# A change to a kernel

A Trainium2 kernel in raw Bass. Each change is traced through the code before it is run; then its result is given, and at the end why.

## The inputs

From the reference program:

~~~python
D_MODEL = 1024
BATCH = 1
SEQ = 512
DEPTH = 1
CHUNK = 64
D_MIX = D_MODEL
D_GMLP = D_MIX // 2
GMLP_GROUPS = 4
GMLP_GROUP_DIM = D_GMLP // GMLP_GROUPS
GMLP_BLOCK = 128
D_SB = D_MIX - D_GMLP
SB_HEADS = 8
SB_HEAD_DIM = D_SB // SB_HEADS
SB_QBLOCK = 128
N_EXPERTS = 64
TOP_K = 8
N_GROUPS = 8
TOPK_GROUPS = 4
D_EXPERT = D_MODEL // 4
D_SHARED = D_EXPERT
ROUTED_SCALE = 2.5
EPS = 1e-6
D_IN = 2 * D_GMLP + 3 * D_SB
kernel_name = 'hybrid_gmlp_stickbreak_moe_block'
_drawn_inputs = setup_inputs
def setup_inputs(seed: int = 0) -> dict:
    key = jax.random.key(seed)
    ks = jax.random.split(key, 24)
    n = lambda k, shape, s: jax.random.normal(k, shape, jnp.float32) * s
    L, D, E, F = DEPTH, D_MODEL, N_EXPERTS, D_EXPERT
    return {
        'x': n(ks[0], (BATCH, SEQ, D), 1.0),
        'c': n(ks[1], (BATCH, D), 1.0),
        'w_ada': n(ks[2], (L, D, 6 * D), 0.5 * D ** -0.5),
        'b_ada': n(ks[3], (L, 6 * D), 0.02),
        'g_pre_mix': 1.0 + n(ks[4], (L, D), 0.02),
        'w_in': n(ks[5], (L, D, D_IN), D ** -0.5),
        'ln_sgu_g': 1.0 + n(ks[6], (L, D_GMLP), 0.02),
        'ln_sgu_b': n(ks[7], (L, D_GMLP), 0.02),
        'w_spatial': n(ks[8], (L, GMLP_GROUPS, GMLP_BLOCK, GMLP_BLOCK), GMLP_BLOCK ** -0.5),
        'b_spatial': 1.0 + n(ks[9], (L, GMLP_GROUPS, GMLP_BLOCK), 0.1),
        'g_branch': 1.0 + n(ks[10], (L, D_MIX), 0.02),
        'w_out': n(ks[11], (L, D_MIX, D), D_MIX ** -0.5),
        'g_post_mix': 1.0 + n(ks[12], (L, D), 0.02),
        'g_pre_ffn': 1.0 + n(ks[13], (L, D), 0.02),
        'w_router': n(ks[14], (L, D, E), D ** -0.5),
        'router_bias': n(ks[15], (L, E), 0.01),
        'w_gate': n(ks[16], (L, E, D, F), D ** -0.5),
        'w_up': n(ks[17], (L, E, D, F), D ** -0.5),
        'w_down': n(ks[18], (L, E, F, D), F ** -0.5),
        'ws_gate': n(ks[19], (L, D, D_SHARED), D ** -0.5),
        'ws_up': n(ks[20], (L, D, D_SHARED), D ** -0.5),
        'ws_down': n(ks[21], (L, D_SHARED, D), D_SHARED ** -0.5),
        'g_post_ffn': 1.0 + n(ks[22], (L, D), 0.02),
    }
def setup_inputs(seed=0):
    import zlib
    import numpy as np
    out = dict(_drawn_inputs(seed))
    spreads = {}
    factors = {'g_pre_mix': 3.143,
     'ln_sgu_g': 6.824,
     'ln_sgu_b': 7.047,
     'g_branch': 4.027,
     'g_post_mix': 3.784,
     'g_post_ffn': 8.0}
    for name, (base, spread) in spreads.items():
        noise = np.random.default_rng([zlib.crc32(name.encode()), seed]).standard_normal(out[name].shape)
        drawn = base * np.exp(spread * noise) if base else spread * noise
        out[name] = __import__('jax').numpy.asarray(drawn.astype(out[name].dtype))
    for name, factor in factors.items():
        out[name] = (out[name] * factor).astype(out[name].dtype)
    return out
~~~

## The kernel

This version passes the check below. Parts that the changes do not touch are left out, as marked.

~~~python
from contextlib import ExitStack
import concourse.bass as bass
from concourse import mybir
F32 = mybir.dt.float32
F32R = mybir.dt.float32r
BF16 = mybir.dt.bfloat16
I32 = mybir.dt.int32
U32 = mybir.dt.uint32
ALU = mybir.AluOpType
ACT = mybir.ActivationFunctionType
AX_X = mybir.AxisListType.X
P = 128
D = 1024
T = 512
TT = T // P
KD = D // P
DG = 512
GROUPS = 4
HEADS = 8
HD = 64
CHUNK = 64
E = 64
TOPK = 8
EG = 8
EPG = E // EG
TOPG = 4
F = 256
KF = F // P
SCALE_ROUTED = 2.5
EPS = 1e-6
NEG = -1.0e30
CAP = 40.0
BANK = 512
OVER = TOPK * T // P
COLS = E + OVER + 2
VC = 6
BIG_ROW = 1 << 17
POOL_K = 2
def block_kernel(nc, x, c, w_ada, b_ada, g_pre_mix, w_in, ln_sgu_g, ln_sgu_b, w_spatial, b_spatial,
                 g_branch, w_out, g_post_mix, g_pre_ffn, w_router, router_bias, w_gate, w_up,
                 w_down, ws_gate, ws_up, ws_down, g_post_ffn, out):
    with ExitStack() as ctx:
        def sem(name):
            return ctx.enter_context(nc.semaphore(name))
        base = 16512
        def at(name, shape, dt, off):
            return nc.alloc_sbuf_tensor_at(name, shape, dt, offset=base + off)
        KB = 1024
# ... lines 49 to 54 left out
        grow = at("grow", [P, D], F32, 24 * KB)
        lng = at("lng", [P, DG], F32, 28 * KB)
        lnb = at("lnb", [P, DG], F32, 30 * KB)
        win3 = at("win3", [P, KD, 512], F32, 32 * KB)
        win012 = at("win012", [P, 3, KD, 512], F32, 48 * KB)
        h1t = at("h1t", [P, KD, T], F32, 96 * KB)
        mixt = at("mixt", [P, KD, T], F32, 96 * KB)
        qt = at("qt", [P, 4, T], F32, 112 * KB)
        kt = at("kt", [P, 4, T], F32, 120 * KB)
        h2t = at("h2t", [P, KD, T], F32, 120 * KB)
        vv = at("vv", [P, TT, 512], F32, 128 * KB)
        wsd = at("wsd", [P, KF, D], F32, 40 * KB)
        ga1 = at("ga1", [P, D], F32, 136 * KB)
        a2 = at("a2", [P, D], F32, 140 * KB)
        wo = at("wo", [P, KD, D], F32, 48 * KB)
        ta = at("ta", [P, 1280], F32, 80 * KB)
        sp_sb = at("sp_sb", [P, 2, 1280], F32, 85 * KB)
        wsgu = at("wsgu", [P, 2, KD, F], F32, 80 * KB)
        xs = at("xs", [P, TT, D], F32, 144 * KB)
        z1 = at("z1", [P, TT, KD, P], F32, 160 * KB)
        u_sb = at("u_sb", [P, TT, DG], F32, 160 * KB)
        v_sb = at("v_sb", [P, TT, DG], F32, 168 * KB)
        sq = at("sq", [P, T], F32, 168 * KB)
        o_sb = at("o_sb", [P, 2, D], F32, 160 * KB)
        h2p = at("h2p", [P, 2, KD, P], F32, 168 * KB)
        hg = at("hg", [P, KD, P], F32, 160 * KB)
        hthi = at("hthi", [P, KD, P], F32R, 164 * KB)
        htlo = at("htlo", [P, KD, P], F32R, 168 * KB)
        ysb = at("ysb", [P, D], F32, 172 * KB)
        b2 = at("b2", [P, D], F32, 176 * KB)
        ga2 = at("ga2", [P, D], F32, 180 * KB)
        junk = at("junk", [P, D], F32, 184 * KB)
        at_sb = at("at_sb", [P, 2, 1280], F32, 184 * KB)
        scores = at("scores", [P, TT, E], F32, 184 * KB)
        biased = at("biased", [P, TT, E], F32, 185 * KB)
        masked = at("masked", [P, TT, E], F32, 186 * KB)
        picked = at("picked", [P, TT, E], F32, 187 * KB)
        sel = at("sel", [P, TT, E], F32, 188 * KB)
        gates = at("gates", [P, TT, E], F32, 189 * KB)
        posm = at("posm", [P, TT, E], F32, 191 * KB)
        rank = at("rank", [P, TT, E], F32, 192 * KB)
        selb = at("selb", [P, TT, E], BF16, 193 * KB)
        small0 = 194 * KB
        smalls = [small0]
        def small(name, shape, dt):
            n = 1
            for s in shape[1:]:
                n *= s
            n *= 2 if dt == BF16 else 4
            t = at(name, shape, dt, smalls[0])
            smalls[0] += -(-n // 32) * 32
            return t
        posb = small("posb", [P, TT, COLS], F32)
        vtab = small("vtab", [P, TT, COLS, VC], BF16)
        negtri = at("negtri", [P, P], F32, small0)
        negones = at("negones", [P, P], F32, small0 + 512)
        negmask = at("negmask", [P, P], BF16, small0 + 1024)
        wsp = at("wsp", [P, GROUPS, P], F32, small0 + 1280)
        wspt = at("wspt", [P, GROUPS, P], F32, small0 + 3328)
        ident = small("ident", [P, P], F32)
        identb = small("identb", [P, P], BF16)
        ones = small("ones", [P, P], F32)
        ustrb = small("ustrb", [P, P], BF16)
        onesb = small("onesb", [P, P], BF16)
        iotab = small("iotab", [P, P], BF16)
        s_onehot = at("s_onehot", [P, TT, P], BF16, 186 * KB)
        sg = small("sg", [P, F], F32)
        act_s = small("act_s", [P, KF, P], F32)
        acthi = at("acthi", [P, KF, P], F32R, 184 * KB)
        actlo = at("actlo", [P, KF, P], F32R, 185 * KB)
        sht = at("sht", [P, 2, KF, P], F32, 136 * KB)
        ysh = at("ysh", [P, 2, D], F32, 72 * KB)
        c_col = small("c_col", [P, KD], F32)
        sc_col = small("sc_col", [P, KD], F32)
# ... lines 129 to 135 left out
        rb = small("rb", [P, E], F32)
        wr = at("wr", [P, KD, E], F32, 36 * KB)
        stat = small("stat", [P, 6, TT], F32)
        var = small("var", [P, 6, TT], F32)
# ... lines 140 to 170 left out
        ps = ctx.enter_context(nc.psum_tensor("ps", [P, 8 * BANK], F32))
        def bank(b, n=1):
            return ps[:, b * BANK:(b + n) * BANK]
        h_rows = nc.dram_tensor("h_rows", [T, D], F32, kind="Internal").ap()
        y_rows = nc.dram_tensor("y_rows", [9 * T, D], F32, kind="Internal").ap()
# ... lines 176 to 184 left out
        wsd_in = sem("wsd_in")
        wr_in = sem("wr_in")
        const_ok = sem("const_ok")
        pool_step = sem("pool_step")
        v_step = sem("v_step")
        a_step = sem("a_step")
# ... lines 191 to 203 left out
        h1_dve = sem("h1_dve")
        wsp_tr = sem("wsp_tr")
        wsp_ok = sem("wsp_ok")
        proj_mm = sem("proj_mm")
        proj_ev = sem("proj_ev")
        vmean_ok = sem("vmean_ok")
        vn_ok = sem("vn_ok")
        mixed_mm = sem("mixed_mm")
        og_ok = sem("og_ok")
        og_tr = sem("og_tr")
        og_ev = sem("og_ev")
        z_mm = sem("z_mm")
        cap_ok = sem("cap_ok")
        ln_ok = sem("ln_ok")
        sp_ok = sem("sp_ok")
        x_mm = sem("x_mm")
        a_ok = sem("a_ok")
        o_mm = sem("o_mm")
        o_ev = sem("o_ev")
        ss_mm = sem("ss_mm")
        wo_mm = sem("wo_mm")
        wo_a = sem("wo_a")
        wo_o = sem("wo_o")
        wo_x = sem("wo_x")
        h2_ok = sem("h2_ok")
        h2_out = [sem(f"h2_out{s}") for s in range(2)]
        h2_tr = sem("h2_tr")
        h2_ev = sem("h2_ev")
        lg_mm = sem("lg_mm")
        sig_ok = sem("sig_ok")
        sgu_mm = sem("sgu_mm")
# ... lines 235 to 287 left out
        CHUNKS = [SC1, SH1, GA1, SC2, SH2, GA2]
        COLG = [2 * DG, 2 * DG + 512, 2 * DG + 1024, DG, 0]
        def win_tile(i):
            return win3 if i == 3 else win012[:, (0 if i == 4 else i)]
        SH_BANK = [3, 0, 1, 3]
        ZOFF = {0: 0, 1: 512, 3: 896, 2: 1024}
        ZW = {j: T - P * j for j in range(TT)}
        def zbank(h):
            return ps[:, (h % 2) * 3 * BANK:(h % 2) * 3 * BANK + 1280]
        ST_X, ST_VS, ST_V, ST_G, ST_S, ST_O = range(6)
        def part(tile, slot, piece, c0, c1):
            if isinstance(slot, int):
                return tile[:, slot, piece, c0:c1]
            return tile[:, bass.ds(slot, 1), piece, c0:c1].rearrange("p s f -> p (s f)")
        def pair_out(ac, A, ct):
            ac.wait_ge(o_mm, 2 * ct + 2)
            if ct >= 1:
                ac.wait_ge(ss_mm, ct)
            A(sq[:, :], bank(6), ACT.Square)
            A(mixt[:, 4 + ct, :], bank(6), ACT.Copy, scale=gb[:, 4 + ct:5 + ct]).then_inc(o_ev, 1)
        block = ctx.enter_context(nc.Block())
        @block.sync
        def _(sp):
# ... lines 311 to 313 left out
            for n in range(4 * len(CHUNKS)):
                g, q = CHUNKS[n // 4], n % 4
                if n >= 2:
                    sp.wait_ge(ada_used, n - 1)
                if n == 12:
                    sp.wait_ge(row_ok, 1)
                    sp.dma_start(grow[:, :], g_pre_ffn.partition_broadcast(P)).then_inc(grow_in, 16)
                if n == 20:
                    sp.wait_ge(row_ok, 3)
                    sp.dma_start(grow[:, :], g_post_ffn.partition_broadcast(P)).then_inc(grow_in, 16)
                sp.dma_start(ada[:, n % 2, :, :], ada_v[:, 2 * q:2 * q + 2, g * D:(g + 1) * D])\
                  .then_inc(ada_in[n % 2], 16)
            sp.wait_ge(row_ok, 4)
            sp.wait_ge(vn_ok, 1)
            sp.wait_ge(proj_mm, 20)
            sp.dma_start(wr[:, :, :], w_router.rearrange("(p k) e -> p k e", k=KD)).then_inc(wr_in, 16)
            def load_piece(e, slot, sems, p_):
                sp.dma_start(raw[:, slot, p_, :], (wg_v, wu_v, wd_v)[p_][bass.ds(e, 1)].rearrange("e p f -> p (e f)"))\
                  .then_inc(sems[p_], 16)
            def load(e, slot, sems, before):
                for p_ in range(3):
                    before(p_)
                    load_piece(e, slot, sems, p_)
            def freed(n):
                sp.wait_ge(hi_ok, n)
                sp.wait_ge(lo_dve, n)
                sp.wait_ge(lo_pool, n)
            for p_ in range(3):
                load_piece(0, 0, w_in_sem[0], p_)
            load_piece(1, 1, w_in_sem[1], 0)
            for t in range(TT):
# ... lines 345 to 373 left out
        @block.gpsimd
        def _(gp):
            step = [0]
            def then(ins):
                step[0] += 1
                ins.then_inc(pool_step, 1)
                gp.wait_ge(pool_step, step[0])
            last_row, last_routed = gp.to_reg(T - 1), gp.to_reg(TOPK * T - 1)
            def pick(tile, op, fill, pattern, mult, base_=0):
                return gp.affine_select(out=tile, in_=tile, compare_op=op, fill=fill, base=base_,
                                        pattern=pattern, channel_multiplier=mult)
            gp.memset(ones[:, :], 1.0)
            gp.memset(onesb[:, :], 1.0)
            gp.memset(ident[:, :], 0.0)
            gp.memset(identb[:, :], 0.0)
            gp.memset(negtri[:, :], -1.0)
            gp.memset(negones[:, :], -1.0)
            gp.memset(negmask[:, :], 0.0)
            gp.memset(ustrb[:, :], 1.0)
            gp.iota(iotab[:, :], [[1, P]], base=0, channel_multiplier=0, allow_small_or_imprecise_dtypes=True)
            gp.iota(iot32[:, :], [[1, OVER]], base=0, channel_multiplier=0, allow_small_or_imprecise_dtypes=True)
            then(gp.iota(iote[:, :], [[0, 1]], base=0, channel_multiplier=1, allow_small_or_imprecise_dtypes=True))
            pick(ident[:, :], ALU.not_equal, 1.0, [[-1, P]], 1)
            pick(identb[:, :], ALU.not_equal, 1.0, [[-1, P]], 1)
            pick(negtri[:, :], ALU.is_ge, 0.0, [[-1, P]], 1)
            pick(negmask[:, :], ALU.is_gt, NEG, [[1, P]], -1)
            then(pick(ustrb[:, :], ALU.is_gt, 0.0, [[1, P]], -1))
            gp.sem_inc(const_ok, 1)
            for i in range(5):
                if i == 0:
                    gp.wait_ge(ada_used, 5)
                if i == 4:
                    gp.wait_ge(proj_mm, 4)
                dst = win_tile(i)
                gp.dma_start(dst[:, :, :] if i == 3 else dst, win_v[:, :, COLG[i]:COLG[i] + 512])\
                  .then_inc(win_in[i], 16)
            gp.wait_ge(proj_mm, 20)
            for k in range(0, KD, 4):
                gp.dma_start(wo[:, k:k + 4, :], wo_v[:, k:k + 4, :]).then_inc(wo_in, 16)
            gp.wait_ge(o_mm, HEADS)
            gp.wait_ge(x_mm, HEADS)
            gp.wait_ge(a_ok, HEADS)
            gp.dma_start(wsgu[:, 0], ws_gate.rearrange("(p k) f -> p k f", k=KD)).then_inc(wsgu_in, 16)
            gp.dma_start(wsgu[:, 1], ws_up.rearrange("(p k) f -> p k f", k=KD)).then_inc(wsgu_in, 16)
            gp.dma_start(wsd[:, :, :], ws_down.rearrange("(p k) n -> p k n", k=KF)).then_inc(wsd_in, 16)
            gp.memset(posb[:, :, E:COLS], -1.0)
            then(gp.memset(vtab[:, :, :, :], 0.0))
            for t in range(TT):
                then(gp.iota(vtab[:, t, :, 0], [[0, COLS]], base=t * P, channel_multiplier=0,
                             allow_small_or_imprecise_dtypes=True))
                then(gp.iota(vtab[:, t, :, 1], [[0, COLS]], base=1, channel_multiplier=1,
                             allow_small_or_imprecise_dtypes=True))
            gp.sem_inc(const_ok, 1)
            def gather(b):
                gp.wait_ge(idx_ok, b + 1)
                gp.sem_inc(gather_go, 1)
                gp.indirect_dma_start(out=hg[:, :, :].rearrange("p k q -> p (k q)"), out_offset=None,
                                      in_=h_rows, in_offset=bass.IndirectOffsetOnAxis(ap=idxg[:, 0:1], axis=0),
                                      bounds_check=last_row, oob_is_err=False).then_inc(gathered, 16)
            def scatter(b):
                gp.wait_ge(y_ok, b + 1)
                gp.wait_ge(idxs_ok, b + 1)
                gp.sem_inc(scatter_go, 1)
                gp.indirect_dma_start(out=y_rows, out_offset=bass.IndirectOffsetOnAxis(ap=idxs[:, 0:1], axis=0),
                                      in_=ysb[:, :], in_offset=None,
                                      bounds_check=last_routed, oob_is_err=False).then_inc(scattered, 16)
            def low_raw(b, wslot, rslot, piece):
                gp.wait_ge(hi_ok, b * 3 + (piece + 1))
                c0 = 2048 - POOL_K * 256
                gp.tensor_tensor(part(wlo, wslot, piece, c0, 2048), raw[:, rslot, piece, c0:2048],
                                 part(whi, wslot, piece, c0, 2048).bitcast(F32), ALU.subtract)\
                  .then_inc(lo_pool, 1)
            def one(b, wslot, rslot, first):
                low_raw(b, wslot, rslot, 0)
                low_raw(b, wslot, rslot, 1)
                gather(b + 1)
                low_raw(b, wslot, rslot, 2)
                if first != 0 and first != 1:
                    scatter(b - 2)
# ... lines 453 to 456 left out
            gp.wait_ge(idx_ok, 1)
            gp.indirect_dma_start(out=hg[:, :, :].rearrange("p k q -> p (k q)"), out_offset=None,
                                  in_=h_rows, in_offset=bass.IndirectOffsetOnAxis(ap=idxg[:, 0:1], axis=0),
                                  bounds_check=last_row, oob_is_err=False).then_inc(gathered, 16)
            one(0, 0, 0, 0)
            one(1, 1, 1, 1)
# ... lines 463 to 484 left out
        def _(ac):
            A = nc.scalar.activation
            step = [0]
            def then(ins):
                step[0] += 1
                ins.then_inc(a_step, 1)
                ac.wait_ge(a_step, step[0])
            def load(dst, src):
                ac.dma_start(dst, src).then_inc(vec_in, 16)
# ... lines 494 to 511 left out
            def take_root(st, c0=0, c1=TT):
                roots[0] += 1
                ac.wait_ge(var_ok, roots[0])
                A(root[:, st, c0:c1], var[:, st, c0:c1], ACT.Sqrt).then_inc(root_ok, 1)
            for t in range(TT):
                ac.wait_ge(x_in[t], 16)
                ins = A(junk[:, :], xs[:, t, :], ACT.Square, accum_out=stat[:, ST_X, t:t + 1])
                ins.then_inc(sumsq, 1) if t == TT - 1 else then(ins)
            take_root(ST_X)
            ac.wait_ge(ab_ok, 1)
            for k in range(0, KD, 2):
                ac.wait_ge(h1_tr, k + 1)
                A(h1t[:, k, :], bank(k % 6), ACT.Identity, bias=b1c[:, k:k + 1], scale=a1c[:, k:k + 1])\
                    .then_inc(h1_act, 1)
            for n in range(20):
                ac.wait_ge(proj_mm, n + 1)
                src = bank(n % 4)
                if n < 4:
                    A(qt[:, n, :], src, ACT.Copy, scale=HD ** -0.5).then_inc(proj_ev, 1)
                elif n < 8:
                    A(kt[:, n - 4, :], src, ACT.Copy).then_inc(proj_ev, 1)
                elif n < 12:
                    A(vv[:, n - 8, :], src, ACT.Copy).then_inc(proj_ev, 1)
                elif n < 16:
                    t = n - 12
                    A(v_sb[:, t, :], src, ACT.Gelu_apprx_tanh, accum_out=stat[:, ST_VS, t:t + 1])\
                        .then_inc(proj_ev, 1)
                else:
                    A(u_sb[:, n - 16, :], src, ACT.Gelu_apprx_tanh).then_inc(proj_ev, 1)
            ac.wait_ge(vmean_ok, 1)
            for t in range(TT):
                ins = A(junk[:, 0:DG], v_sb[:, t, :], ACT.Square, accum_out=stat[:, ST_V, t:t + 1])
                ins.then_inc(sumsq, 1) if t == TT - 1 else then(ins)
            take_root(ST_V)
            ac.wait_ge(og_ok, GROUPS)
            for t in range(TT):
                ins = A(junk[:, 0:DG], u_sb[:, t, :], ACT.Square, accum_out=stat[:, ST_G, t:t + 1])
                ins.then_inc(sumsq, 1) if t == TT - 1 else then(ins)
            take_root(ST_G)
            for k in range(4):
                ac.wait_ge(og_tr, k + 1)
                A(mixt[:, k, :], bank(4 + k), ACT.Copy, scale=gb[:, k:k + 1]).then_inc(og_ev, 1)
            for h in range(HEADS + 1):
                if h < HEADS:
                    ac.wait_ge(cap_ok, h + 1)
                    then(A(ta[:, :], ta[:, :], ACT.Exp))
                    A(ta[:, :], ta[:, :], ACT.Ln, bias=1.0).then_inc(ln_ok, 1)
                if h >= 1:
                    g = h - 1
                    ac.wait_ge(x_mm, g + 1)
                    if g >= 2:
                        ac.wait_ge(o_mm, g - 1)
                    A(at_sb[:, g % 2, :], zbank(g), ACT.Exp).then_inc(a_ok, 1)
                if h >= 3 and h % 2 == 1:
                    pair_out(ac, A, (h - 3) // 2)
            pair_out(ac, A, 3)
            take_root(ST_X)
            def shared_silu(t):
                ac.wait_ge(sgu_mm, t + 1)
                if t >= 1:
                    ac.wait_ge(sact_ok, t)
                A(sg[:, :], bank(SH_BANK[t])[:, 0:F], ACT.Silu).then_inc(ssg_ok, 1)
            def shared_evac(t):
                ac.wait_ge(sat_tr, t + 1)
                if t >= 2:
                    ac.wait_ge(sdn_mm, t - 1)
                A(sht[:, t % 2], bank(6)[:, 0:F].rearrange("p (k q) -> p k q", k=KF), ACT.Copy)\
                    .then_inc(sat_ev, 1)
            def shared_rows(t):
                ac.wait_ge(sdn_mm, t + 1)
                if t >= 2:
                    ac.wait_ge(ysh_out[t % 2], 16)
                A(ysh[:, t % 2, :], bank(4, 2), ACT.Copy).then_inc(sdn_ev, 1)
            def high(b, wslot, rslot, piece, landed):
                ac.wait_ge(*landed)
                A(part(whi, wslot, piece, 0, 2048), raw[:, rslot, piece, :], ACT.Copy).then_inc(hi_ok, 1)
            for t in range(TT):
                ac.wait_ge(wo_mm, t + 1)
# ... lines 590 to 593 left out
                if t >= 2:
                    ac.wait_ge(h2_ok, t - 1)
                A(o_sb[:, t % 2, :], pa, ACT.Copy, scale=rs[:, ST_G, t:t + 1]).then_inc(wo_a, 1)
                ac.wait_ge(wo_o, t + 1)
                A(junk[:, :], o_sb[:, t % 2, :], ACT.Square, accum_out=stat[:, ST_S, t:t + 1]).then_inc(sumsq, 1)
# ... lines 599 to 604 left out
                ac.wait_ge(h2_tr, t + 1)
                A(h2t[:, :, t * P:(t + 1) * P], pa.rearrange("p (k q) -> p k q", k=KD), ACT.Copy)\
                    .then_inc(h2_ev, 1)
            ac.wait_ge(lg_mm, 1)
# ... lines 609 to 623 left out
            def silu(b):
                ac.wait_ge(gu_mm, b + 1)
                A(sg[:, :], bank(2)[:, 0:F], ACT.Silu).then_inc(silu_ok, 1)
            def ht_high(b):
                ac.wait_ge(ht_tr, b + 1)
                A(hthi[:, :, :], bank(0, 2).rearrange("p (k q) -> p k q", k=KD), ACT.Copy).then_inc(hthi_ok, 1)
            def y_out(b):
                ac.wait_ge(scattered, b * 16)
                A(ysb[:, :], bank(4, 2), ACT.Copy).then_inc(y_ok, 1)
            def one(b, wslot, rslot, landed, first):
                if first >= 1:
# ... lines 635 to 650 left out
                if first == 2:
                    A(ysb[:, :], bank(4, 2), ACT.Copy).then_inc(y_ok, 1)
                if first > 2:
                    y_out(b - 2)
# ... lines 655 to 678 left out
        def _(pe):
            mm = pe.matmul
            def transpose(o, i):
                return pe.transpose(o, i, ident[:, :])
            pe.wait_ge(const_ok, 1)
            pe.wait_ge(z_ok, TT)
            def h1_transposes(k):
                for t in range(TT):
                    ins = transpose(bank(k % 6)[:, t * P:(t + 1) * P], z1[:, t, k, :])
                ins.then_inc(h1_tr, 1)
            for k in range(6):
                h1_transposes(k)
            for ch in range(2):
                pe.wait_ge(acc_ok, ch + 1)
                cols = acc[:, ch, :].rearrange("p (q k) -> p k q", k=KD)
                for k in range(KD):
                    ins = mm(ps[:, 6 * BANK + ch * KD + k:6 * BANK + ch * KD + k + 1], cols[:, k, :],
                             ones[:, 0:1], start=True, stop=True)
                ins.then_inc(mod_mm, 1)
            pe.wait_ge(h1_act, 1)
# ... lines 699 to 707 left out
            def modulation_row(ch):
                pe.wait_ge(acc_ok, ch + 1)
                if ch > 2:
                    pe.wait_ge(row_ok, ch - 2)
                for hf in range(2):
                    ins = mm(bank(6 + hf), ones[:, :], acc[:, ch % 2, hf * 512:(hf + 1) * 512],
                             start=True, stop=True)
                ins.then_inc(mod_mm, 1)
            for n in range(20):
# ... lines 717 to 724 left out
                for k in range(KD):
                    wk = w[:, k, :]
                    if g < 2:
                        ins = mm(bank(m), wk[:, m * P:(m + 1) * P], h1t[:, k, :], start=(k == 0), stop=(k == KD - 1))
                    else:
                        ins = mm(bank(m), h1t[:, k, m * P:(m + 1) * P], wk, start=(k == 0), stop=(k == KD - 1))
                ins.then_inc(proj_mm, 1)
            modulation_row(5)
# ... lines 733 to 735 left out
            for g in range(GROUPS):
                mm(bank(g), wspt[:, g, :], v_sb[:, :, g * P:(g + 1) * P], start=True, stop=True).then_inc(mixed_mm, 1)
            pe.wait_ge(row_ok, 4)
            pe.wait_ge(og_ok, GROUPS)
# ... lines 740 to 742 left out
                ins.then_inc(og_tr, 1)
            pe.wait_ge(og_ev, 4)
            def scores_mm(h):
                r0, ct = HD * (h % 2), h // 2
                if h >= 2:
                    pe.wait_ge(a_ok, h - 1)
                z = zbank(h)
                for j in (0, 1, 3, 2):
                    mm(z[:, ZOFF[j]:ZOFF[j] + ZW[j]], kt[r0:r0 + HD, ct, j * P:(j + 1) * P],
                       qt[r0:r0 + HD, ct, j * P:T], start=(j != 3), stop=True, skip_group_check=True)
                for j in (0, 1, 3, 2):
                    ins = mm(z[:, ZOFF[j]:ZOFF[j] + P], identb[:, :], negmask[:, :], start=False, stop=True,
                             skip_group_check=True)
                ins.then_inc(z_mm, 1)
            def sums_mm(h):
                pe.wait_ge(sp_ok, h + 1)
                z = zbank(h)
                for j in range(TT):
                    for j2 in range(j, TT):
                        o = ZOFF[j] + P * (j2 - j)
                        ins = mm(z[:, o:o + ZW[j2]], (negtri if j == j2 else negones)[:, :],
                                 sp_sb[:, h % 2, ZOFF[j2]:ZOFF[j2] + ZW[j2]], start=False, stop=True,
                                 skip_group_check=True)
                ins.then_inc(x_mm, 1)
            def values_mm(h):
                r0, ct = HD * (h % 2), h // 2
                pe.wait_ge(a_ok, h + 1)
                if h % 2 == 0 and h >= 2:
                    pe.wait_ge(o_ev, ct)
                for j in range(TT):
                    ins = mm(bank(6)[r0:r0 + HD, j * P:T], vv[:, j, h * HD:(h + 1) * HD],
                             at_sb[:, h % 2, ZOFF[j]:ZOFF[j] + ZW[j]], start=(j == 0), stop=(j == TT - 1),
                             skip_group_check=True)
                ins.then_inc(o_mm, 1)
            def squares_mm(ct):
                pe.wait_ge(o_ev, ct + 1)
                for t in range(TT):
                    ins = mm(ps[:, 7 * BANK + 4 * t + ct:7 * BANK + 4 * t + ct + 1], sq[:, t * P:(t + 1) * P],
                             ones[:, 0:1], start=True, stop=True)
                ins.then_inc(ss_mm, 1)
            scores_mm(0)
# ... lines 784 to 793 left out
            def out_proj(t):
# ... lines 795 to 801 left out
                for br in range(2):
                    for hf in range(2):
                        for k in range(4):
                            ins = mm(bank(b0 + 2 * br + hf), mixt[:, 4 * br + k, t * P:(t + 1) * P],
                                     wo[:, 4 * br + k, hf * 512:(hf + 1) * 512], start=(k == 0), stop=(k == 3))
                ins.then_inc(wo_mm, 1)
            def h2_transposes(t):
                pe.wait_ge(h2_ok, t + 1)
                for k in range(KD):
                    ins = transpose(ps[:, (t % 2) * 4 * BANK + k * P:(t % 2) * 4 * BANK + (k + 1) * P],
                                    h2p[:, t % 2, k, :])
                ins.then_inc(h2_tr, 1)
            def router(t):
                pe.wait_ge(h2_ev, t + 1)
                for k in range(KD):
                    ins = mm(ps[:, 2 * BANK + t * E:2 * BANK + (t + 1) * E], h2t[:, k, t * P:(t + 1) * P],
                             wr[:, k, :], start=(k == 0), stop=(k == KD - 1))
                if t == TT - 1:
                    ins.then_inc(lg_mm, 1)
            def shared_up(t):
                if t == 3:
                    pe.wait_ge(sact_ok, 1)
                for k in range(KD):
                    ins = mm(bank(SH_BANK[t]), h2t[:, k, t * P:(t + 1) * P], wsgu[:, :, k, :],
                             start=(k == 0), stop=(k == KD - 1))
                ins.then_inc(sgu_mm, 1)
            def shared_tr(t):
                pe.wait_ge(sact_ok, t + 1)
                if t == 0:
                    pe.wait_ge(h2_ok, TT)
                for k in range(KF):
                    ins = transpose(bank(6)[:, k * P:(k + 1) * P], act_s[:, k, :])
                ins.then_inc(sat_tr, 1)
            def shared_down(t):
                pe.wait_ge(sat_ev, t + 1)
                if t >= 1:
                    pe.wait_ge(sdn_ev, t)
                for hf in range(2):
                    for k in range(KF):
                        ins = mm(bank(4 + hf), sht[:, t % 2, k, :], wsd[:, k, hf * 512:(hf + 1) * 512],
                                 start=(k == 0), stop=(k == KF - 1))
                ins.then_inc(sdn_mm, 1)
            def positions():
                pe.wait_ge(sel_ok, 1)
                for t in range(TT):
                    for t2 in range(t + 1):
                        ins = mm(ps[:, 7 * BANK + t * E:7 * BANK + (t + 1) * E], (ustrb if t2 == t else onesb)[:, :],
                                 selb[:, t2, :], start=(t2 == 0), stop=(t2 == t))
                ins.then_inc(cnt_mm, 1)
            def indices(b):
                pe.wait_ge(onehot_ok, b + 1)
                for t in range(TT):
                    ins = mm(ps[:, 7 * BANK:7 * BANK + VC], s_onehot[:, t, :], vcur[:, t, :],
                             start=(t == 0), stop=(t == TT - 1))
                ins.then_inc(idx_mm, 1)
            def rows_in(b):
                pe.wait_ge(gathered, b * 16 + 16)
                for k in range(KD):
                    ins = transpose(ps[:, k * P:(k + 1) * P], hg[:, k, :])
                ins.then_inc(ht_tr, 1)
            def wpart(tile, slot, lo, n_, k):
                if n_ == 2:
                    v = tile[:, slot, 0:2, k * F:(k + 1) * F] if isinstance(slot, int) else \
                        tile[:, bass.ds(slot, 1), 0:2, k * F:(k + 1) * F].rearrange("p s g f -> p (s g) f")
                    return v
                return part(tile, slot, 2, k * 512, (k + 1) * 512)
            def gate_up(b, slot):
                pe.wait_ge(lo_dve, b * 3 + 2)
                pe.wait_ge(lo_pool, b * 3 + 2)
                pe.wait_ge(htlo_ok, b + 1)
                for k in range(KD):
                    hi, lo = wpart(whi, slot, 0, 2, k), wpart(wlo, slot, 0, 2, k)
                    mm(bank(2), hthi[:, k, :], hi, start=(k == 0), stop=False)
                    mm(bank(2), hthi[:, k, :], lo, start=False, stop=False)
                    ins = mm(bank(2), htlo[:, k, :], hi, start=False, stop=(k == KD - 1))
                ins.then_inc(gu_mm, 1)
            def down(b, slot, first=False):
                pe.wait_ge(lo_dve, b * 3 + 3)
                pe.wait_ge(lo_pool, b * 3 + 3)
# ... lines 881 to 890 left out
            def acts_tr(b):
                pe.wait_ge(act_ok, b + 1)
                for k in range(KF):
                    ins = transpose(ps[:, 3 * BANK + k * P:3 * BANK + (k + 1) * P], act_s[:, k, :])
                ins.then_inc(at_tr, 1)
            def one(b, slot, prev, first):
                gate_up(b, slot)
                rows_in(b + 1)
                if first >= 1:
                    down(b - 1, prev, first == 1)
                indices(b + 2)
                acts_tr(b)
# ... lines 903 to 911 left out
            shared_up(0)
            pe.wait_ge(wr_in, 16)
            router(0)
            router(1)
# ... lines 916 to 958 left out
        def _(v):
            V = nc.vector
            step = [0]
            def then(ins):
                step[0] += 1
                ins.then_inc(v_step, 1)
                v.wait_ge(v_step, step[0])
            sums = [0]
            vars_ = [0]
            def factor(st, width, c0=0, c1=TT, src=None, wait=True):
                if wait:
                    sums[0] += 1
# ... lines 971 to 987 left out
            def weigh(ch):
                if ch >= 2:
                    v.wait_ge(mod_mm, ch - 1)
                for q in range(4):
                    n = 4 * ch + q
                    v.wait_ge(ada_in[n % 2], 16 * (n // 2 + 1))
                    for r in range(2):
                        k = 2 * q + r
                        src = ada[:, n % 2, r, :]
                        if k == 0:
                            ins = V.tensor_scalar(acc[:, ch % 2, :], src, sc_col[:, 0:1], None, ALU.mult)
                        else:
                            ins = V.scalar_tensor_tensor(out=acc[:, ch % 2, :], in0=src, scalar=sc_col[:, k:k + 1],
                                                         in1=acc[:, ch % 2, :], op0=ALU.mult, op1=ALU.add)
                        if r == 0:
                            then(ins)
                        else:
                            ins.then_inc(ada_used, 1)
                            v.wait_ge(ada_used, n + 1)
# ... lines 1007 to 1024 left out
            def mod_row(ch, dst, gain, plus_one):
                v.wait_ge(mod_mm, ch + 1)
                if plus_one:
                    ins = V.scalar_tensor_tensor(out=dst[:, :], in0=bank(6, 2), scalar=1.0, in1=dst[:, :],
                                                 op0=ALU.add, op1=ALU.add)
                else:
                    ins = V.tensor_tensor(dst[:, :], bank(6, 2), dst[:, :], ALU.add)
                if gain:
                    then(ins)
                    v.wait_ge(grow_in, 16 * gain)
                    ins = V.tensor_tensor(dst[:, :], dst[:, :], grow[:, :], ALU.mult)
                ins.then_inc(row_ok, 1)
            weigh(2)
            mod_row(2, ga1, 1, False)
            weigh(3)
            mod_row(3, a2, 2, True)
            weigh(4)
            mod_row(4, b2, 0, False)
            v.wait_ge(proj_ev, 16)
            then(V.tensor_scalar(nt[:, :], stat[:, ST_VS, :], -1.0 / DG, None, ALU.mult))
            for t in range(TT):
                ins = V.tensor_scalar(v_sb[:, t, :], v_sb[:, t, :], nt[:, t:t + 1], None, ALU.add)
            ins.then_inc(vmean_ok, 1)
            weigh(5)
            factor(ST_V, DG)
            for t in range(TT):
                then(V.scalar_tensor_tensor(out=v_sb[:, t, :], in0=v_sb[:, t, :], scalar=rs[:, ST_V, t:t + 1],
                                            in1=lng[:, :], op0=ALU.mult, op1=ALU.mult))
                ins = V.tensor_tensor(v_sb[:, t, :], v_sb[:, t, :], lnb[:, :], ALU.add)
                ins.then_inc(vn_ok, 1) if t == TT - 1 else then(ins)
            mod_row(5, ga2, 3, False)
            for g in range(GROUPS):
                v.wait_ge(mixed_mm, g + 1)
                V.scalar_tensor_tensor(out=u_sb[:, :, g * P:(g + 1) * P],
                                       in0=bank(g).rearrange("p (t q) -> p t q", t=TT), scalar=bsp[:, g:g + 1],
                                       in1=u_sb[:, :, g * P:(g + 1) * P], op0=ALU.add, op1=ALU.mult)\
                    .then_inc(og_ok, 1)
            factor(ST_G, DG)
            v.sem_inc(rs_g_ok, 1)
            for h in range(HEADS + 1):
                if h < HEADS:
                    v.wait_ge(z_mm, h + 1)
                    if h >= 1:
                        v.wait_ge(sp_ok, h)
                    V.tensor_scalar(ta[:, :], zbank(h), CAP, None, ALU.min).then_inc(cap_ok, 1)
                    v.wait_ge(ln_ok, h + 1)
                    if h >= 2:
                        v.wait_ge(x_mm, h - 1)
                    V.tensor_tensor(sp_sb[:, h % 2, :], zbank(h), ta[:, :], ALU.max).then_inc(sp_ok, 1)
            v.wait_ge(ss_mm, 4)
            then(V.tensor_reduce(stat[:, ST_X, :],
                                 ps[:, 7 * BANK:7 * BANK + 16].rearrange("p (t c) -> p t c", t=TT), AX_X, ALU.add))
            factor(ST_X, DG, wait=False)
            v.sem_inc(rs_sb_ok, 1)
            for t in range(TT):
                o = o_sb[:, t % 2, :]
                pb = ps[:, ((t % 2) * 4 + 2) * BANK:((t % 2) * 4 + 4) * BANK]
                v.wait_ge(wo_a, t + 1)
                V.scalar_tensor_tensor(out=o, in0=pb, scalar=rs[:, ST_X, t:t + 1], in1=o,
                                       op0=ALU.mult, op1=ALU.add).then_inc(wo_o, 1)
                factor(ST_S, D, t, t + 1)
                then(V.scalar_tensor_tensor(out=o, in0=o, scalar=rs[:, ST_S, t:t + 1], in1=ga1[:, :],
                                            op0=ALU.mult, op1=ALU.mult))
                V.tensor_tensor(xs[:, t, :], xs[:, t, :], o, ALU.add).then_inc(wo_x, 1)
# ... lines 1089 to 1097 left out
            def shared_act(t):
                v.wait_ge(ssg_ok, t + 1)
                if t >= 1:
                    v.wait_ge(sat_tr, t)
                V.tensor_tensor(act_s[:, :, :].rearrange("p k q -> p q k"),
                                bank(SH_BANK[t])[:, F:2 * F].rearrange("p (q k) -> p q k", k=KF),
                                sg[:, :].rearrange("p (q k) -> p q k", k=KF), ALU.mult).then_inc(sact_ok, 1)
# ... lines 1105 to 1108 left out
            for t in range(TT):
                for g in range(EG):
                    ins = V.max(top2[:, t, g, :], biased[:, t, g * EPG:(g + 1) * EPG])
            then(ins)
            then(V.tensor_tensor(gs[:, :, :], top2[:, :, :, 0], top2[:, :, :, 1], ALU.add))
# ... lines 1114 to 1125 left out
            then(V.tensor_reduce(gm[:, :, :], gcmp[:, :, :, :], AX_X, ALU.add))
            then(V.tensor_scalar(gm[:, :, :], gm[:, :, :], float(TOPG), None, ALU.is_lt))
            shared_act(1)
            gmb = gm[:, :, :].unsqueeze(3).to_broadcast([P, TT, EG, EPG])
# ... lines 1130 to 1134 left out
            for t in range(TT):
                ins = V.max(top8[:, t, :], masked[:, t, :])
            then(ins)
            for t in range(TT):
# ... lines 1139 to 1149 left out
            for t in range(TT):
                ins = V.tensor_tensor_scan(rank[:, t, :], ones[:, 0:E], sel[:, t, :], 0.0, ALU.mult, ALU.add)
            then(ins)
            then(V.tensor_tensor(rank[:, :, :], rank[:, :, :], sel[:, :, :], ALU.subtract))
            then(V.tensor_scalar(rank[:, :, :], rank[:, :, :], float(T), None, ALU.mult))
            v.wait_ge(const_ok, 2)
# ... lines 1156 to 1165 left out
            def over_count():
                v.wait_ge(count_mm, 1)
                cnt = ps[0:E, 6 * BANK:6 * BANK + 1]
                then(V.tensor_scalar(ext[:, 0:1], cnt, 128.5, None, ALU.is_gt))
                for lim in (256.5, 384.5):
                    then(V.scalar_tensor_tensor(out=ext[:, 0:1], in0=cnt, scalar=lim, in1=ext[:, 0:1],
                                                op0=ALU.is_gt, op1=ALU.add))
                V.tensor_copy(extb[:, :], ext[:, 0:1]).then_inc(ext_ok, 1)
            def over_select():
                v.wait_ge(start_mm, 1)
                then(V.tensor_copy(ext[:, 1:2], ps[0:E, 6 * BANK + 1:6 * BANK + 2]))
                V.tensor_copy(nover[:, :], ps[0:1, 6 * BANK + 2:6 * BANK + 3])
                then(V.tensor_scalar(tmp32[:, :], iot32[:, :], ext[:, 1:2], None, ALU.subtract))
                then(V.tensor_scalar(selx[:, :], tmp32[:, :], 0.0, None, ALU.is_ge))
                then(V.scalar_tensor_tensor(out=selx[:, :], in0=tmp32[:, :], scalar=ext[:, 0:1], in1=selx[:, :],
                                            op0=ALU.is_lt, op1=ALU.mult))
                then(V.scalar_tensor_tensor(out=jm[:, :], in0=tmp32[:, :], scalar=1.0, in1=selx[:, :],
                                            op0=ALU.add, op1=ALU.mult))
                V.tensor_scalar(jm[:, :], jm[:, :], -float(P), None, ALU.mult).then_inc(selx_ok, 1)
            def over_tables():
                v.wait_ge(over_mm, 1)
                V.tensor_copy(offs[:, :], ps[:, 6 * BANK + 128:6 * BANK + 128 + OVER])
                V.tensor_copy(eid[:, :], ps[0:1, 6 * BANK + 64:6 * BANK + 64 + OVER]).then_inc(over_ok, 1)
            PER = 6
            def col(tile, b, *rest):
                if isinstance(b, int):
                    return tile[:, b:b + 1]
                return tile[:, bass.ds(b, 1)]
            def onehot(b):
                src = vtab[:, :, b, :] if isinstance(b, int) else \
                    vtab[:, :, bass.ds(b, 1), :].rearrange("p t b v -> p t (b v)")
                V.tensor_copy(vcur[:, :, :], src)
                for t in range(TT):
                    pcol = posb[:, t, b:b + 1] if isinstance(b, int) else posb[:, t, bass.ds(b, 1)]
                    ins = V.tensor_scalar(s_onehot[:, t, :], iotab[:, :], pcol, None, ALU.is_equal)
                ins.then_inc(onehot_ok, 1)
# ... lines 1202 to 1204 left out
                def chained(ins):
                    k[0] += 1
                    ins.then_inc(v_loop, 1)
                    v.wait_ge(v_loop, b * PER + k[0])
# ... lines 1209 to 1218 left out
            def low(b, wslot, rslot, piece):
                v.wait_ge(hi_ok, b * 3 + (piece + 1))
                c1 = 2048 - POOL_K * 256
                V.tensor_tensor(part(wlo, wslot, piece, 0, c1), raw[:, rslot, piece, 0:c1],
                                part(whi, wslot, piece, 0, c1).bitcast(F32), ALU.subtract).then_inc(lo_dve, 1)
            def times_up(b):
                v.wait_ge(silu_ok, b + 1)
                V.scalar_tensor_tensor(out=act_s[:, :, :].rearrange("p k q -> p q k"),
                                       in0=sg[:, :].rearrange("p (q k) -> p q k", k=KF), scalar=col(gater, b),
                                       in1=bank(2)[:, F:2 * F].rearrange("p (q k) -> p q k", k=KF),
                                       op0=ALU.mult, op1=ALU.mult).then_inc(act_ok, 1)
            def ht_low(b):
                v.wait_ge(hthi_ok, b + 1)
                V.tensor_tensor(htlo[:, :, :], bank(0, 2).rearrange("p (k q) -> p k q", k=KD),
                                hthi[:, :, :].bitcast(F32), ALU.subtract).then_inc(htlo_ok, 1)
            def acts_split(b):
                v.wait_ge(at_tr, b + 1)
                src = bank(3)[:, 0:F].rearrange("p (k q) -> p k q", k=KF)
                V.tensor_copy(acthi[:, :, :], src).then_inc(acthi_ok, 1)
                v.wait_ge(acthi_ok, b + 1)
                V.tensor_tensor(actlo[:, :, :], src, acthi[:, :, :].bitcast(F32), ALU.subtract).then_inc(actlo_ok, 1)
            def rows_of(b):
                if not (isinstance(b, int) and b == 0):
                    v.wait_ge(scattered, b * 16)
                V.tensor_copy(idxs[:, :], col(destr, b)).then_inc(idxs_ok, 1)
# ... lines 1244 to 1280 left out
            for t in range(TT):
                v.wait_ge(y_in[t], 16)
                for r in range(1, 9):
                    ins = V.tensor_tensor(yall[:, t, 0, :], yall[:, t, 0, :], yall[:, t, r, :], ALU.add)
                    ins.then_inc(ysum_ok, 1) if r == 8 else then(ins)
                factor(ST_S, D, t, t + 1)
                then(V.scalar_tensor_tensor(out=yall[:, t, 0, :], in0=yall[:, t, 0, :], scalar=rs[:, ST_S, t:t + 1],
                                            in1=ga2[:, :], op0=ALU.mult, op1=ALU.mult))
                V.tensor_tensor(xs[:, t, :], xs[:, t, :], yall[:, t, 0, :], ALU.add).then_inc(out_ok, 1)
_INS = ['x', 'c', 'w_ada', 'b_ada', 'g_pre_mix', 'w_in', 'ln_sgu_g', 'ln_sgu_b', 'w_spatial', 'b_spatial',
        'g_branch', 'w_out', 'g_post_mix', 'g_pre_ffn', 'w_router', 'router_bias', 'w_gate', 'w_up',
        'w_down', 'ws_gate', 'ws_up', 'ws_down', 'g_post_ffn']
def kernel(**inputs):
# ... lines 1294 to 1299 left out
    for name in _INS:
# ... lines 1301 to 1303 left out
        args.append(nc.dram_tensor(f"in_{name}_dram", a.shape, _mybir.dt.from_np(a.dtype),
                                   kind="ExternalInput").ap())
    args.append(nc.dram_tensor("out_0_dram", (T, D), _mybir.dt.float32, kind="ExternalOutput").ap())
# ... lines 1307 to 1310 left out
~~~

## The check

Each version is built for the chip and then run in the instruction-level simulator with its race detector on. The run must end, and the outputs must be finite and agree with the reference within bounds. A version can fail by a data race, a semaphore race, a deadlock, NaN or inf, wrong values, a read of memory that it has not written, or a refusal by the build. The simulator fills memory that was never written with NaN and refuses most reads of bytes that still belong to an earlier tile. The race detector takes semaphore waits and drains, with what follows from them, as order. Queue order serves between TensorE's matmuls and transposes, except in the row-tile case below; on another engine it does not order a compute instruction's write after an earlier compute instruction's read, whatever the distance. It also counts as data races, when nothing orders them, two engines on one PSUM bank and 32-partition quadrant, reads included; two matmuls from different row tiles of one tiling mode into one bank and quadrant; and two Pool instructions in which different Q7 cores both read or both write the same 16 partitions, the cores being counted from each operand's start partition. A wait on an engine's compute instruction covers its earlier compute instructions. Most reads of SBUF or PSUM bytes last written under another tensor's name are refused, padding included.

## Change 1, to the kernel above

~~~diff
--- before.py
+++ after.py
@@ -67,14 +67,15 @@
         ga1 = at("ga1", [P, D], F32, 136 * KB)
         a2 = at("a2", [P, D], F32, 140 * KB)
         wo = at("wo", [P, KD, D], F32, 48 * KB)
-        ta = at("ta", [P, 1280], F32, 80 * KB)
-        sp_sb = at("sp_sb", [P, 2, 1280], F32, 85 * KB)
+        ta = at("ta", [P, 2, 1280], F32, 32 * KB)
+        sphi = at("sphi", [P, 2, 1280], F32R, 80 * KB)
+        splo = at("splo", [P, 2, 1280], F32R, 160 * KB)
         wsgu = at("wsgu", [P, 2, KD, F], F32, 80 * KB)
         xs = at("xs", [P, TT, D], F32, 144 * KB)
         z1 = at("z1", [P, TT, KD, P], F32, 160 * KB)
         u_sb = at("u_sb", [P, TT, DG], F32, 160 * KB)
         v_sb = at("v_sb", [P, TT, DG], F32, 168 * KB)
-        sq = at("sq", [P, T], F32, 168 * KB)
+        sq = at("sq", [P, T], F32, 170 * KB)
         o_sb = at("o_sb", [P, 2, D], F32, 160 * KB)
         h2p = at("h2p", [P, 2, KD, P], F32, 168 * KB)
         hg = at("hg", [P, KD, P], F32, 160 * KB)
@@ -106,10 +107,11 @@
             return t
         posb = small("posb", [P, TT, COLS], F32)
         vtab = small("vtab", [P, TT, COLS, VC], BF16)
-        negtri = at("negtri", [P, P], F32, small0)
-        negones = at("negones", [P, P], F32, small0 + 512)
+        negtri = at("negtri", [P, P], F32R, small0)
+        negones = at("negones", [P, P], F32R, small0 + 512)
         negmask = at("negmask", [P, P], BF16, small0 + 1024)
         wsp = at("wsp", [P, GROUPS, P], F32, small0 + 1280)
+        tri = at("tri", [P, P], F32, 190 * KB)
         wspt = at("wspt", [P, GROUPS, P], F32, small0 + 3328)
         ident = small("ident", [P, P], F32)
         identb = small("identb", [P, P], BF16)
@@ -216,6 +218,8 @@
         cap_ok = sem("cap_ok")
         ln_ok = sem("ln_ok")
         sp_ok = sem("sp_ok")
+        sphi_ok = sem("sphi_ok")
+        splo_ok = sem("splo_ok")
         x_mm = sem("x_mm")
         a_ok = sem("a_ok")
         o_mm = sem("o_mm")
@@ -326,7 +330,6 @@
             sp.wait_ge(row_ok, 4)
             sp.wait_ge(vn_ok, 1)
             sp.wait_ge(proj_mm, 20)
-            sp.dma_start(wr[:, :, :], w_router.rearrange("(p k) e -> p k e", k=KD)).then_inc(wr_in, 16)
             def load_piece(e, slot, sems, p_):
                 sp.dma_start(raw[:, slot, p_, :], (wg_v, wu_v, wd_v)[p_][bass.ds(e, 1)].rearrange("e p f -> p (e f)"))\
                   .then_inc(sems[p_], 16)
@@ -386,8 +389,7 @@
             gp.memset(onesb[:, :], 1.0)
             gp.memset(ident[:, :], 0.0)
             gp.memset(identb[:, :], 0.0)
-            gp.memset(negtri[:, :], -1.0)
-            gp.memset(negones[:, :], -1.0)
+            gp.memset(tri[:, :], -1.0)
             gp.memset(negmask[:, :], 0.0)
             gp.memset(ustrb[:, :], 1.0)
             gp.iota(iotab[:, :], [[1, P]], base=0, channel_multiplier=0, allow_small_or_imprecise_dtypes=True)
@@ -395,7 +397,9 @@
             then(gp.iota(iote[:, :], [[0, 1]], base=0, channel_multiplier=1, allow_small_or_imprecise_dtypes=True))
             pick(ident[:, :], ALU.not_equal, 1.0, [[-1, P]], 1)
             pick(identb[:, :], ALU.not_equal, 1.0, [[-1, P]], 1)
-            pick(negtri[:, :], ALU.is_ge, 0.0, [[-1, P]], 1)
+            gp.tensor_scalar(negones[:, :], ones[:, :], -1.0, None, ALU.mult)
+            then(pick(tri[:, :], ALU.is_ge, 0.0, [[-1, P]], 1))
+            then(gp.tensor_copy(negtri[:, :], tri[:, :]))
             pick(negmask[:, :], ALU.is_gt, NEG, [[1, P]], -1)
             then(pick(ustrb[:, :], ALU.is_gt, 0.0, [[1, P]], -1))
             gp.sem_inc(const_ok, 1)
@@ -415,6 +419,7 @@
             gp.wait_ge(a_ok, HEADS)
             gp.dma_start(wsgu[:, 0], ws_gate.rearrange("(p k) f -> p k f", k=KD)).then_inc(wsgu_in, 16)
             gp.dma_start(wsgu[:, 1], ws_up.rearrange("(p k) f -> p k f", k=KD)).then_inc(wsgu_in, 16)
+            gp.dma_start(wr[:, :, :], w_router.rearrange("(p k) e -> p k e", k=KD)).then_inc(wr_in, 16)
             gp.dma_start(wsd[:, :, :], ws_down.rearrange("(p k) n -> p k n", k=KF)).then_inc(wsd_in, 16)
             gp.memset(posb[:, :, E:COLS], -1.0)
             then(gp.memset(vtab[:, :, :, :], 0.0))
@@ -551,11 +556,16 @@
             for k in range(4):
                 ac.wait_ge(og_tr, k + 1)
                 A(mixt[:, k, :], bank(4 + k), ACT.Copy, scale=gb[:, k:k + 1]).then_inc(og_ev, 1)
+            nc.scalar.preload_act_table_set("natural_log_exp_and_others")
             for h in range(HEADS + 1):
                 if h < HEADS:
                     ac.wait_ge(cap_ok, h + 1)
-                    then(A(ta[:, :], ta[:, :], ACT.Exp))
-                    A(ta[:, :], ta[:, :], ACT.Ln, bias=1.0).then_inc(ln_ok, 1)
+                    then(A(ta[:, h % 2], ta[:, h % 2], ACT.Exp))
+                    A(ta[:, h % 2], ta[:, h % 2], ACT.Ln, bias=1.0).then_inc(ln_ok, 1)
+                    ac.wait_ge(sp_ok, h + 1)
+                    if h >= 2:
+                        ac.wait_ge(x_mm, h - 1)
+                    A(sphi[:, h % 2], ta[:, h % 2], ACT.Copy).then_inc(sphi_ok, 1)
                 if h >= 1:
                     g = h - 1
                     ac.wait_ge(x_mm, g + 1)
@@ -755,14 +765,16 @@
                              skip_group_check=True)
                 ins.then_inc(z_mm, 1)
             def sums_mm(h):
-                pe.wait_ge(sp_ok, h + 1)
+                pe.wait_ge(splo_ok, h + 1)
                 z = zbank(h)
-                for j in range(TT):
-                    for j2 in range(j, TT):
+                for const, pairs in ((negtri, [(j, j) for j in range(TT)]),
+                                     (negones, [(j, j2) for j in range(TT) for j2 in range(j + 1, TT)])):
+                    for j, j2 in pairs:
                         o = ZOFF[j] + P * (j2 - j)
-                        ins = mm(z[:, o:o + ZW[j2]], (negtri if j == j2 else negones)[:, :],
-                                 sp_sb[:, h % 2, ZOFF[j2]:ZOFF[j2] + ZW[j2]], start=False, stop=True,
-                                 skip_group_check=True)
+                        for sp_part in (sphi, splo):
+                            ins = mm(z[:, o:o + ZW[j2]], const[:, :],
+                                     sp_part[:, h % 2, ZOFF[j2]:ZOFF[j2] + ZW[j2]], start=False, stop=True,
+                                     skip_group_check=True)
                 ins.then_inc(x_mm, 1)
             def values_mm(h):
                 r0, ct = HD * (h % 2), h // 2
@@ -1064,13 +1076,14 @@
             for h in range(HEADS + 1):
                 if h < HEADS:
                     v.wait_ge(z_mm, h + 1)
-                    if h >= 1:
-                        v.wait_ge(sp_ok, h)
-                    V.tensor_scalar(ta[:, :], zbank(h), CAP, None, ALU.min).then_inc(cap_ok, 1)
+                    if h >= 2:
+                        v.wait_ge(splo_ok, h - 1)
+                    V.tensor_scalar(ta[:, h % 2], zbank(h), CAP, None, ALU.min).then_inc(cap_ok, 1)
                     v.wait_ge(ln_ok, h + 1)
-                    if h >= 2:
-                        v.wait_ge(x_mm, h - 1)
-                    V.tensor_tensor(sp_sb[:, h % 2, :], zbank(h), ta[:, :], ALU.max).then_inc(sp_ok, 1)
+                    V.tensor_tensor(ta[:, h % 2], zbank(h), ta[:, h % 2], ALU.max).then_inc(sp_ok, 1)
+                    v.wait_ge(sphi_ok, h + 1)
+                    V.tensor_tensor(splo[:, h % 2], ta[:, h % 2], sphi[:, h % 2].bitcast(F32), ALU.subtract)\
+                        .then_inc(splo_ok, 1)
             v.wait_ge(ss_mm, 4)
             then(V.tensor_reduce(stat[:, ST_X, :],
                                  ps[:, 7 * BANK:7 * BANK + 16].rearrange("p (t c) -> p t c", t=TT), AX_X, ALU.add))
~~~

### Trace

1. Hunks in order.
 - Layout: `ta` becomes two slots at 32 KB. `sp_sb` goes; `sphi` (F32R, 80 KB) and `splo` (F32R, 160 KB) come in. `sq` moves from 168 to 170 KB.
 - `negtri` and `negones` become F32R at the same bytes; `tri` (F32) is new at 190 KB.
 - Semaphores `sphi_ok` and `splo_ok` are new.
 - The `wr` load leaves the sync queue and joins the gpsimd queue after the `wsgu` loads.
 - Pool builds `tri`, then copies it to `negtri`; `negones` comes from `ones` times -1.
 - ACT: a table preload, slotted `ta`, and a Copy into `sphi`.
 - PE: `sums_mm` waits `splo_ok` and runs two matmuls per pair.
 - DVE: the max is in place in `ta`; a subtract writes `splo`; the waits change.

2. Extents. Each of `ta`, `sphi` and `splo` takes 2*1280*4 = 10240 bytes, 10 KB.
 - `ta` is 32–42 KB, over `win3` (32–48), `wr` (36–38) and the first part of `wsd` (40–48).
 - `sphi` is 80–90, over `win012` (48–96) and `wsgu` (80–96); `wo` ends at 80.
 - `splo` is 160–170, over `u_sb` (160–168), the first 2 KB of `v_sb`, and later `o_sb` and `h2p`. It ends exactly where `sq` (170–172) begins.
 - `tri` is 512 bytes at 190 KB, inside `at_sb` (184–194). `gates` ends at 190 and `posm` begins at 191.

3. Is `ta` written while `win3` or its readers live? The first write is the min at h=0, behind `v.wait_ge(z_mm, 1)`. `z_mm` comes from PE after all projection matmuls, and a wait covers PE's earlier instructions. PE reads `win3` only in projections 12–15. Ordered. The place of `raw` is in left-out lines. The sync loads before its `TT` loop stay as they were; the region 36–38 held a live `wr` from then on in the passing version, while 32–36 and 38–42 cannot be settled from printed lines. The printed waits `row_ok, 4` and `vn_ok, 1` fit `grow`, `lng` and `lnb` at 24–32 as the target of the early slot-1 piece.

4. Does the moved `wr` load hit live `ta`? Gpsimd waits `o_mm`, `x_mm` and `a_ok` at 8. `x_mm` 8 needs `splo_ok` 8, which is DVE's last access to `ta`. ACT's last `ta` read, the Copy at h=7, comes before `a_ok` 8. So `wr` and `wsd` both land after `ta` is dead. `pe.wait_ge(wr_in, 16)` still stands before `router(0)`, and `wr_in` has one DMA adding 16. The sync queue loses only an increment, with no printed wait there depending on it.

5. Constants. Pool memsets `ones` and `tri`; the `then` on `iote` waits for them. `negones` is a tensor_scalar from `ones`; `tri` is masked in place under `then`; only after that is it copied to `negtri`, again under `then`. The later waited `ustrb` pick covers `negones`. Then `const_ok` rises, and PE waits `const_ok, 1` first. Both matmul constants are written under their own names as F32R, by computing instructions. The values -1 and 0 survive any rounding. All operands start at partition 0, so the Q7 cores keep their own 16 partitions. Pool writing F32R already happens in `low_raw`. Nothing here touches PSUM, so the Trainium skill's GPSIMD page raises no bar.

6. Could `at_sb` overwrite `tri` too early? ACT's first `at_sb` write waits `x_mm` 1, which follows PE's wait on `const_ok`, which follows the waited copy. Closed.

7. First trip, h=0. DVE waits `z_mm` 1, writes min into slot 0, `cap_ok` 1. ACT: Exp with `then`, Ln, `ln_ok` 1, then waits `sp_ok` 1. DVE: max of `zbank(0)` and `ta` slot 0 in place, `sp_ok` 1. ACT copies to `sphi` slot 0, `sphi_ok` 1. DVE subtracts into `splo` slot 0, `splo_ok` 1. PE's `sums_mm(0)` may run. The subtract reads DVE's own max through the chain `sp_ok` to `sphi_ok`, so no same-engine read runs without a semaphore, which the Trainium skill's VectorE page warns of.

8. Is the first `splo` write safe over `u_sb` and `v_sb`? Before `sphi_ok` 1, ACT finished its squares of `u_sb` and waited `og_tr` up to 4, so PE's branch transposes are done. PE's mixing reads of `v_sb` precede `z_mm`. DVE's own writes to `u_sb` were waited on by ACT through `og_ok`. Ordered on every side.

9. Middle trip, h=4 (slot 0, last used at h=2).
 - `ta`: DVE waits `splo_ok` 3, so its subtract of h=2 is done; that subtract had waited `sphi_ok` 3, so ACT's Copy has read. Safe.
 - `sphi`: ACT waits `x_mm` 3, so PE's sums of h=2 have read; PE itself had waited `splo_ok` 3, so DVE's read of `sphi` is done too.
 - `splo`: DVE has no direct wait on `x_mm` now. Is a wait lost? DVE waits `sphi_ok` 5, which ACT raises only after waiting `x_mm` 3. The order passes through ACT.

10. Deadlock? At trip h ACT waits `x_mm` h-1 before the Copy. At trip h-1 it already waited `x_mm` h for none other than g=h-2, that is value h-1, so this is met. `cap_ok` h+1 needs `z_mm` h+1, whose `scores_mm(h)` needs `a_ok` h-1, raised in ACT's trip h-1. `sums_mm(h)` now also needs ACT's Copy, which stands in trip h ahead of the Exp for h-1, so even a PE order with `values_mm(h-1)` before `sums_mm(h)` goes through. The PE driver lines 784–793 are left out. Last trip: h=8 runs only the Exp for g=7, after `x_mm` 8; no new wait.

11. PSUM. DVE reads banks of `zbank(h)` while ACT reads those of h-1: three banks apart. PE's sums into `zbank(h)` wait `splo_ok` h+1, behind the max by DVE order and by semaphores. Regions: o = `ZOFF[j]`+128(j2-j), width `ZW[j2]`; for j=1, j2=3: 768–896, inside bank 1. For j=0, j2=3: 384–512. No bank crossed. All sums use `start=False`, so the reordering of diagonal before off-diagonal, and the two passes, just add. Bits were set by the score matmuls.

12. Values. hi rounded plus lo rounded restores nearly fp32, multiplied by exact -1 or 0. Each pair appears once per part: 4 diagonal and 6 off-diagonal, 20 matmuls. Both operands of each are F32R, as in `gate_up`. ACT Copy into F32R is the form of `high`, the subtract with `.bitcast(F32)` that of `low`.

13. `sq` at 170–172: earlier it is `v_sb` t=1, read by PE before `z_mm`; ACT's write follows `o_mm` 2. Later `h2p` comes after `ss_mm` and `wo_mm`. `o_sb` over `splo`: ACT writes after `wo_mm`, behind `x_mm` 8 on PE. `wsgu` over `sphi`: gpsimd waited `x_mm` 8. All closed.

14. The preload names a set that the Trainium skill's ScalarE page lists with both exp and ln, and copy is in every set. It writes no tensor. Whether the builder takes that call is not shown by any printed line. The named set holds what the loop uses.

15. Weighing: no fault found in the printed lines. What is left is the call in step 14, and unseen uses of 32–42 KB or of the old names. The riskiest new access is the `splo` write without its own wait on `x_mm`; ACT's `ac.wait_ge(x_mm, h - 1)` before the `sphi` Copy closes it. The forecast is a pass.

Verdict before the run: it passes the check (chance of passing: 84 in 100).

### Result

The version passed the check.

## Why change 1 passed

A near version failed with a data race:

~~~text
RaceCondition: Single-core race (core 0)
WRITE(junk_87) without proper synchronization with prior op READ(tri_104) which is Pool instruction #20, but this WRITE is only synchronized with Pool instructions through #4.
Prior Instruction I-405 :  PL TensorCopy wait:S[pool_step]>=2 out=[dt.float32r@negtri_100_set:[[128, 128], [1, 128]]] in=[dt.float32@tri_104_set:[[128, 128], [1, 128]]] 
Current Instruction I-717 : ACT Activation wait:S[x_in0]>=16 out=[dt.float32@junk_87_set:[[1024, 128], [1, 1024]], dt.float32@stat_130_set:[[24, 128], [1, 1]]] in=[dt.float32@xs_74_set:[[4096, 128], [1, 1024]], 0, 1, 0] func=ActivationFunctionType.Square  update:S[a_step]++1
~~~

From that version to this one:

~~~diff
--- before.py
+++ after.py
@@ -112,5 +112,5 @@
         negmask = at("negmask", [P, P], BF16, small0 + 1024)
         wsp = at("wsp", [P, GROUPS, P], F32, small0 + 1280)
-        tri = at("tri", [P, P], F32, 184 * KB)
+        tri = at("tri", [P, P], F32, 190 * KB)
         wspt = at("wspt", [P, GROUPS, P], F32, small0 + 3328)
         ident = small("ident", [P, P], F32)
@@ -400,5 +400,5 @@
             gp.tensor_scalar(negones[:, :], ones[:, :], -1.0, None, ALU.mult)
             then(pick(tri[:, :], ALU.is_ge, 0.0, [[-1, P]], 1))
-            gp.tensor_copy(negtri[:, :], tri[:, :])
+            then(gp.tensor_copy(negtri[:, :], tri[:, :]))
             pick(negmask[:, :], ALU.is_gt, NEG, [[1, P]], -1)
             then(pick(ustrb[:, :], ALU.is_gt, 0.0, [[1, P]], -1))
~~~

The easiest place to break was the new scratch tile `tri`, which Pool writes and copies into `negtri` at the start, while ACT works early as well. ACT's first loop, `A(junk[:, :], xs[:, t, :], ACT.Square, ...)`, waits on `x_in[t]`, and the message says that write is synchronized with Pool only through instruction #4, while the copy is #20.

`junk` is 128 by 1024 F32, 4 KB per partition, 184 to 188 KB. With `tri` at 184 KB both start at the same byte, so the near version fails: WRITE(junk_87) against READ(tri_104), the Pool TensorCopy. The rule comes from the message: a write needs an order after another engine's earlier read. In this version `tri = at("tri", [P, P], F32, 190 * KB)` occupies 190 to 190.5 KB, beyond `junk`. Of the printed tiles only `at_sb` (184 to 194 KB) covers it, and that is written after `x_mm` 1, behind PE's `const_ok` wait and Pool's waited steps.

The `splo` write also holds: DVE waits `sphi_ok`, which ACT raises after `ac.wait_ge(x_mm, h - 1)`.

On a chip. No chip run of this version is shown, and a pass in the simulator leaves that open.

The trace in hindsight. The trace closed the loop's real risk in step 9, where the `splo` write gets its order from `x_mm` through ACT's `sphi_ok`; the waits at h=4 (3, 3 and 5) recount correctly, as do the 20 matmuls of step 12. The gap is `junk`: steps 2 and 6 place `tri` against `gates`, `posm` and `at_sb` and never name `junk`, whose end at 188 KB is what keeps the early Square loop clear. Step 3 left the place of `raw` open and step 10 the left-out PE driver; the pass settles both for the simulator, and that the builder takes the preload call of step 14.

To carry over. When a change adds a scratch tile at a fixed address for start-up constants, list every tile over those bytes, shared scratch such as `junk` included, and check that each early writer on another engine waits for the last read or lies outside the range.
